# A change to a kernel

A Trainium2 kernel in raw Bass for eight cores. Each change is traced through the code before it is run; then its result is given, and at the end why.

## The inputs

From the reference program:

~~~python
D_MODEL = 2048
BATCH = 1
SEQ = 128
DEPTH = 1
DEC_BATCH = 1
DEC_SEQ = 512
PAST_LEN = 128
GRID_W = 64
D_A = 1024
H_B = 32
HEAD_DIM = 64
D_B = H_B * HEAD_DIM
LORA_W = 96
LORA_A = 96
LORA_G = 256
N_DIR = 2
PEER_HEADS = 8
N_KEYS = 128
N_EXPERTS = N_KEYS * N_KEYS
D_KEY = 256
HALF_KEY = D_KEY // 2
PEER_TOPK = 16
TOKEN_BLOCK = 128
RMS_EPS = 1e-6
GN_EPS = 64e-5
IN_WIDTHS = (D_A, D_A, D_A, D_B, D_B, D_B, LORA_W, LORA_W, LORA_A, LORA_A, LORA_G, D_MODEL, D_MODEL)
D_IN = 3 * D_A + 3 * D_B + 2 * LORA_W + 2 * LORA_A + LORA_G + 2 * D_MODEL
kernel_name = "hybrid_conv_rwkv7_peer_prefix_dit"
_drawn_inputs = setup_inputs
def setup_inputs(seed: int = 0) -> dict:
    key = jax.random.key(seed)
    ks = iter(jax.random.split(key, 32))
    nrm = lambda shape, s: jax.random.normal(next(ks), shape, jnp.float32) * s
    L = DEPTH
    return {
        "x_prompt": nrm((BATCH, SEQ, D_MODEL), 1.0),
        "x_sample": nrm((DEC_BATCH, DEC_SEQ, D_MODEL), 1.0),
        "state_rwkv": nrm((DEC_BATCH, L, N_DIR, H_B, HEAD_DIM, HEAD_DIM), 0.5),
        "c": nrm((DEC_BATCH, D_MODEL), 1.0),
        "c_ctx": nrm((D_MODEL,), 1.0),
        "w_ada": nrm((L, D_MODEL, 6 * D_MODEL), 0.5 * D_MODEL ** -0.5),
        "b_ada": nrm((L, 6 * D_MODEL), 0.01),
        "norm1_g": 1.0 + nrm((L, D_MODEL), 0.1),
        "norm2_g": 1.0 + nrm((L, D_MODEL), 0.1),
        "w_in": nrm((L, D_MODEL, D_IN), D_MODEL ** -0.5),
        "conv_w": nrm((L, 3, D_A), 0.5),
        "w_out_a": nrm((L, D_A, D_MODEL), D_A ** -0.5),
        "w0": nrm((L, N_DIR, D_B), 1.0),
        "w_up": nrm((L, N_DIR, LORA_W, D_B), 0.5 * LORA_W ** -0.5),
        "a0": nrm((L, N_DIR, D_B), 0.1),
        "a_up": nrm((L, N_DIR, LORA_A, D_B), 0.5 * LORA_A ** -0.5),
        "g_up": nrm((L, LORA_G, D_B), LORA_G ** -0.5),
        "k_k": 0.85 + nrm((L, D_B), 0.05),
        "k_a": 1.0 + nrm((L, D_B), 0.05),
        "r_k": nrm((L, H_B, HEAD_DIM), 0.1),
        "ln_g": 1.0 + nrm((L, D_B), 0.1),
        "ln_b": nrm((L, D_B), 0.01),
        "w_o": nrm((L, D_B, D_MODEL), D_B ** -0.5),
        "w_mix": nrm((L, D_MODEL, D_MODEL), D_MODEL ** -0.5),
        "w_q": nrm((L, D_MODEL, PEER_HEADS * D_KEY), D_MODEL ** -0.5),
        "sub_keys": nrm((L, 2, PEER_HEADS, N_KEYS, HALF_KEY), HALF_KEY ** -0.5),
        "u_tab": nrm((L, N_EXPERTS, D_MODEL), D_MODEL ** -0.5),
        "v_tab": nrm((L, N_EXPERTS, D_MODEL), 0.5),
        "final_g": 1.0 + nrm((D_MODEL,), 0.1),
    }
def setup_inputs(seed=0):
    import zlib
    import numpy as np
    out = dict(_drawn_inputs(seed))
    spreads = {}
    factors = {'state_rwkv': 8.0, 'b_ada': 2.871, 'k_k': 26.677, 'ln_g': 4.888, 'ln_b': 47.477}
    for name, (base, spread) in spreads.items():
        noise = np.random.default_rng([zlib.crc32(name.encode()), seed]).standard_normal(out[name].shape)
        drawn = base * np.exp(spread * noise) if base else spread * noise
        out[name] = __import__('jax').numpy.asarray(drawn.astype(out[name].dtype))
    for name, factor in factors.items():
        out[name] = (out[name] * factor).astype(out[name].dtype)
    return out
~~~

## The kernel

This version passes the check below. Parts that the changes do not touch are left out, as marked.

~~~python
from contextlib import ExitStack
import numpy as np
import concourse.bass as bass
from concourse import mybir
F32 = mybir.dt.float32
F32R = mybir.dt.float32r
U32 = mybir.dt.uint32
ALU = mybir.AluOpType
ACT = mybir.ActivationFunctionType
AX = mybir.AxisListType
P = 128
N_CORES = 8
# ... lines 13 to 20 left out
HEAD = 64
# ... lines 22 to 25 left out
TOPK = 16
# ... lines 27 to 45 left out
UNITS = 2 * PAIRS
N_GROUPS = NJ // PAIRS
# ... lines 48 to 50 left out
class WeightStream:
    def __init__(self, nc, ctx, name, dram):
# ... lines 53 to 59 left out
        self.used = nc.alloc_semaphore(name + "_used")
# ... lines 61 to 64 left out
    def split_hi(self, act, r, slot):
# ... lines 66 to 68 left out
        act.activation(self.hi[:, slot, :], self.raw[:, slot, :], ACT.Copy).then_inc(self.hi_done, 1)
# ... lines 70 to 73 left out
    def products(self, pe, r, slot, out, x_hi, x_lo, columns):
        pe.wait_ge(self.lo_done, 2 * r + slot + 1)
        for k in range(UK):
            w_hi = self.hi[:, slot, k * P:(k + 1) * P]
            w_lo = self.lo[:, slot, k * P:(k + 1) * P]
            for n, (w, x) in enumerate(((w_hi, x_hi), (w_hi, x_lo), (w_lo, x_hi))):
                for bank, t0, t1 in columns:
                    last = pe.matmul(out[:, bank, 0:t1 - t0], w, x[:, slot * UK + k, t0:t1],
# ... lines 82 to 84 left out
def mod_tile(dve, m, tile, cond_rows, mod, prod, done, count):
    for g in range(2):
        if count + g:
            dve.wait_ge(done, count + g)
        dve.tensor_tensor_reduce(prod, tile, cond_rows[:, g, :], 1.0, 0.0, ALU.mult, ALU.add, mod[:, m, g:g + 1]
                                 ).then_inc(done, 1)
def modulation(nc, io, mod, cond_rows):
# ... lines 92 to 96 left out
    with ExitStack() as ctx:
        sb = lambda name, *shape: ctx.enter_context(nc.sbuf_tensor("m_" + name, [P, *shape], F32))
        sem = lambda name: nc.alloc_semaphore("m_" + name)
# ... lines 100 to 107 left out
        cond_done, part_done, copied, turned, mod_done, tile_done = (
            sem("cond_done"), sem("part"), sem("copied"), sem("turned"), sem("done"), sem("tile"))
# ... lines 110 to 127 left out
        def _(act):
# ... lines 129 to 131 left out
            for i in range(N):
# ... lines 133 to 135 left out
                act.activation(sums[:, i % 2, :], ps[:, i % 2, :], ACT.Copy).then_inc(copied, 1)
        @block.vector
        def _(dve):
# ... lines 139 to 156 left out
            dve.tensor_tensor(early, early, bias[:, 0:MOD_EARLY, None].to_broadcast((P, MOD_EARLY, 2)), ALU.add)
# ... lines 158 to 181 left out
def norm(nc, io, name, x, gain, scale, shift, out_hi, out_lo, x_dram):
    with ExitStack() as ctx:
        sb = lambda n, *shape: ctx.enter_context(nc.sbuf_tensor(name + n, [P, *shape], F32))
        sem = lambda n: nc.alloc_semaphore(name + n)
# ... lines 186 to 201 left out
        def _(act):
# ... lines 203 to 211 left out
            for k in range(KT):
                act.wait_ge(shifted, len(GROUPS) * (k + 1))
                act.activation(out_hi[:, k, :], out[:, k % 2, :], ACT.Copy).then_inc(hi_done, 1)
# ... lines 215 to 228 left out
        def _(dve):
            dve.wait_ge(loaded, 48)
            dve.tensor_scalar(amp[:], scale, 1.0, None, ALU.add).then_inc(amp_done, 1)
# ... lines 232 to 237 left out
            for k in range(KT):
# ... lines 239 to 242 left out
                for col, t0, t1 in GROUPS:
                    dve.tensor_scalar(out[:, k % 2, t0:t1], out[:, k % 2, t0:t1], amp[:, k, col:col + 1],
                                      shift[:, k, col:col + 1], ALU.mult, ALU.add).then_inc(shifted, 1)
# ... lines 246 to 250 left out
def in_scan_order(kind):
    bank, first, end = kind[-1]
# ... lines 253 to 255 left out
    return ((None, None, slice(0, n)), (bank, backward(x1, x1 + GRID_W), slice(n, n + GRID_W)),
            (bank, backward(own, own + OWN_S), slice(n + GRID_W, n + N_OWN)))
def project(nc, io, name, dram, tiles, x_hi, x_lo, late=None):
    with ExitStack() as ctx:
        sem = lambda n: nc.alloc_semaphore(name + n)
# ... lines 261 to 295 left out
        def _(act):
            for slot in range(2):
                ws.split_hi(act, 0, slot)
            for r in range(N):
# ... lines 300 to 307 left out
                for bank, src, dst in in_scan_order(columns):
                    if bank is None and len(columns) == 2:
                        last = act.activation(halves(out[:, s, dst]), ps[:, s, :, 0:HALF], func)
                    elif bank is None:
                        last = act.activation(out[:, s, dst], ps[:, s, 0, dst], func)
                    else:
                        last = act.activation(out[:, s, dst], ps[:, s, bank, src], func)
# ... lines 315 to 320 left out
        def _(dve):
# ... lines 322 to 331 left out
            if late:
# ... lines 333 to 335 left out
                dve.tensor_tensor(rest, rest, bias[:, MOD_EARLY:, None].to_broadcast((P, N_LATE, 2)), ALU.add)
TOK = 64
NS, NCH = 6, 12
CH_X0, CH_X1, CH_OWN_A, CH_Y, CH_OWN_B = range(7, 12)
STEPS_IN_CHAIN = 7
# ... lines 341 to 348 stand in the diff
OUT_STACKS = (4, 5)
WITH_READ = ((CH_X1, 0), (CH_OWN_A, 1), (CH_OWN_B, 2))
PREP_PE = ("w0", "w1", "a0", "a1", "sq0", "sq1", "cum00", "cum01", "cum10", "cum11")
PREP_ACT = ("square0", "square1", "sg0", "sg1", "aa0", "aa1", "log0", "log1", "root0", "root1",
# ... lines 353 to 359 stand in the diff
    return c // 2 - OUT_STACKS[0]
def state_of(c):
    return c if c < STEPS_IN_CHAIN else STEPS_IN_CHAIN
def rwkv(nc, io, s_stored):
    W = UNITS * HEAD
    with ExitStack() as ctx:
        def sb(name, *shape, dt=F32):
            return ctx.enter_context(nc.sbuf_tensor("r_" + name, [P, *shape], dt))
        sem = lambda name: nc.alloc_semaphore("r_" + name)
        masks, causal = sb("masks", LEVELS_DONE + 1, TOK), sb("causal", 2, TOK)
        ident, eye64 = sb("ident", P), sb("eye64", TOK)
        lm, head_ones, par = sb("lm", 2 * TOK), sb("head_ones", P), sb("par", NJ, 4)
# ... lines 372 to 376 left out
        aa, em, e_l, e_h = sb("aa", PAIRS, NV), sb("em", PAIRS, NCH, 2, TOK), sb("e_l", PAIRS, N_OUT), sb("e_h", 2, PAIRS, NCH)
        sg = sb("sg", NS, W)
        root = lambda p: em[:, p].rearrange("p c m t -> p (c m t)")[:, 0:NV]
        a_t, b_t, k_t = sb("a_t", PAIRS, NV), sb("b_t", PAIRS, NV), sb("k_t", PAIRS, NV)
        r_t, rkd = sb("r_t", 2, PAIRS, N_OUT), sb("rkd", PAIRS, N_OUT)
# ... lines 382 to 388 stand in the diff
        s_hat, z, s_a = sb("s_hat", 2, PAIRS, HEAD), sb("z", PAIRS, HEAD), sb("s_a", PAIRS, HEAD)
        from_b, s_out = sb("from_b", 4, PAIRS, HEAD), sb("s_out", PAIRS, HEAD)
        hop, c_q, c_stay = sb("hop", PAIRS, N_SUMS), sb("c_q", PAIRS, N_SUMS), sb("c_stay", PAIRS, 4)
        c_a, c_b = sb("c_a", PAIRS, 4), sb("c_b", PAIRS, 4)
        picked = sb("picked", 2, PAIRS, 2, NO)
        bank = ctx.enter_context(nc.psum_tensor("r_bank", [P, 6, 512], F32))
# ... lines 395 to 401 left out
        ml_done, xt_part, xt_ready, x_ready = sem("ml"), sem("xt_part"), sem("xt"), sem("x")
        mx_out, mx_in, add_out = sem("mx_out"), sem("mx_in"), sem("add_out")
# ... lines 404 to 411 left out
        after = lambda names, i, name: len(names) * i + names.index(name) + 1
# ... lines 413 to 417 left out
        half = lambda f: slice(f * TOK, (f + 1) * TOK)
        cols = lambda c: slice(c * TOK, (c + 1) * TOK)
        out_cols = lambda c: slice((c - CH_X1) * TOK, (c - CH_X1 + 1) * TOK)
# ... lines 421 to 423 left out
        PH = ((0, 0), (0, 1), (1, 0), (1, 1))
        HALF_V = NV // 2
        aux_low = aux[:, :, 0:HALF_V]
        pq_first = lambda s: 4 if s % 2 == 0 else 2
# ... lines 428 to 438 stand in the diff
                if i >= 2:
                    pe.wait_ge(sel_in, i - 1)
                if i:
                    wait_act(pe, i - 1, "em11")
            else:
                wait_act(pe, i, "sg0")
            for s in W_STACKS[n]:
                place = aux[:, s % 4 // 2, (s % 2) * W:(s % 2 + 1) * W].rearrange("p (a n) -> p a n", a=PAIRS)
# ... lines 447 to 476 left out
        def turn_pe(pe, i, s):
# ... lines 478 to 484 left out
            for k, src in enumerate((b_t, k_t, kv, a_t)):
                if s >= PQ_STACKS and k < K_V:
                    continue
                for p in range(PAIRS):
                    of = src[:, p, 1, s * P:(s + 1) * P] if k == K_V else src[:, p, s * P:(s + 1) * P]
                    last = pe.transpose(bank[:, k // 2, (k % 2) * W + p * P:(k % 2) * W + (p + 1) * P], of, ident[:])
            last.then_inc(t_out, 1)
        def products_pe(pe, i, s):
# ... lines 493 to 500 left out
            for p in range(PAIRS):
                for h in range(2):
                    for c in chunks_of(s):
                        f = c % 2
                        pe.matmul(bank[half(f), 2 + h, p * TOK:(p + 1) * TOK], k_t[half(h), p, cols(c)], a_t[half(h), p, cols(c)],
                                  start=True, stop=True)
            for n, left in enumerate((b_t, k_t)):
                for p in range(PAIRS):
                    for h in range(2):
                        for c in chunks_of(s) if s in OUT_STACKS else ():
                            f, t0 = c % 2, (1 + n) * P + p * TOK
                            pe.matmul(bank[half(f), 2 + h, t0:t0 + TOK], left[half(h), p, cols(c)],
                                      r_t[half(h), i % 2, p, out_cols(c)], start=True, stop=True)
            for p in range(PAIRS):
                for h in range(2):
                    for c in chunks_of(s):
                        last = pe.matmul(bank[half(c % 2), 4 + h, p * TOK:(p + 1) * TOK], b_t[half(h), p, cols(c)], a_t[half(h), p, cols(c)],
                                         start=True, stop=True)
            last.then_inc(b_out, 1)
        def first_w_pe(pe, i, n):
# ... lines 521 to 526 left out
            for s in (2 * n, 2 * n + 1):
                for p, h in PH:
                    for c in chunks_of(s):
                        f, at = c % 2, (s % 2) * W + unit(p, h).start
                        last = pe.matmul(bank[half(f), 4 + n % 2, at:at + HEAD], ka[half(f), s, q_of(p, h), :],
                                         tok[half(f), s, K_V, unit(p, h)], start=True, stop=True)
            last.then_inc(w_out, 1)
        def bonus_pe(pe, i):
            pe.wait_ge(w_in, N_W * (i + 1))
            for p in range(PAIRS):
                for slot in range(2):
                    at = slot * UNITS + 2 * p
                    last = pe.matmul(bank[:, 4, at:at + 2], rkd[:, p, slot * P:(slot + 1) * P], head_ones[:, 0:P:HEAD],
                                     start=True, stop=True)
            last.then_inc(bonus_out, 1)
# ... lines 542 to 578 stand in the diff
                pe.wait_ge(g_in, NS * i + s - 1)
            for p, h in PH:
                for c in chunks_of(s):
                    f = c % 2
                    place = bank[half(f), s % 2, :].rearrange("p (k n) -> p k n", k=2)[:, :, unit(p, h)]
                    last = pe.matmul(place, xt[half(f), s, q_of(p, h), :], tok[half(f), s, K_A:K_W + 1, unit(p, h)],
                                     start=True, stop=True)
            last.then_inc(g_out, 1)
# ... lines 587 to 598 stand in the diff
            tk = lambda f, k, p, h: tok[half(f), s, k, unit(p, h)]
            with_state = lambda f: 2 * s + f < STEPS_IN_CHAIN or 2 * s + f == CH_X1
            with_sum = lambda f: 2 * s + f <= CH_X1
            for p in range(PAIRS) if s < PQ_STACKS else ():
                for f, h in ((0, 0), (1, 1), (0, 1), (1, 0)):
# ... lines 604 to 613 left out
            for c, n in WITH_READ:
                if c // 2 == s:
                    f = c % 2
                    for p, h in PH:
                        place = (aux[half(h), 1, n * P + p * TOK:n * P + (p + 1) * TOK] if f else
                                 pq_bank(s, 1)[half(h), p * TOK:(p + 1) * TOK])
# ... lines 620 to 643 left out
        def outputs_pe(pe, i):
# ... lines 645 to 649 left out
            for p in range(PAIRS):
                for c, n in WITH_READ:
                    for h in range(2):
                        at = slot_of(c) * P + p * HEAD
                        last = pe.matmul(O_BANKS[h][half(c % 2), at:at + HEAD], read_t[half(h), n, p, :], state[c](h, p),
# ... lines 655 to 665 left out
        def prepare_act(act, k, i):
# ... lines 667 to 690 left out
            if k >= 6:
# ... lines 692 to 695 left out
                flat = em[:, p].rearrange("p c m t -> p c (m t)")
                if n == 0:
                    act.activation(by_half(flat[:, 0:8]), aux[:].rearrange("p a (s t) -> p a s t", t=P), ACT.Exp, scale=DECAY_RATE
                                   ).then_inc(prep_act, 1)
                else:
                    four = aux[:, :, 0:2 * P].rearrange("p a (s t) -> p a s t", t=P)
                    act.activation(by_half(flat[:, 8:12]), four, ACT.Exp, scale=DECAY_RATE)
                    act.activation(e_l[:, p].rearrange("p (s a t) -> p a s t", a=2, t=TOK), four[:, :, :, 0:TOK],
# ... lines 704 to 709 left out
        def turn_act(act, i, s):
            act.wait_ge(t_out, NS * i + s + 1)
            if s < PQ_STACKS:
                act.activation(tok[:, s, K_B:K_W].rearrange("p k n -> p (k n)"), bank[:, 0:2].rearrange("p a n -> p (a n)"), ACT.Copy
                               ).then_inc(tok_in, 1)
            else:
                act.activation(tok[:, s, K_V:K_W].rearrange("p k n -> p (k n)"), bank[:, 1], ACT.Copy).then_inc(tok_in, 1)
            act.wait_ge(b_out, NS * i + s + 1)
            act.activation(m[:, s].rearrange("p (h a) t -> p h (a t)", a=2), bank[:, 4:6, 0:P], ACT.Copy).then_inc(m_in, 1)
        def first_w_act(act, i, n):
            act.wait_ge(w_out, N_W * i + n + 1)
            act.activation(tok[:, 2 * n:2 * n + 2, K_W, :], bank[:, 4 + n % 2].rearrange("p (s n) -> p s n", s=2), ACT.Copy
# ... lines 722 to 737 stand in the diff
                act.activation(tok[:, s, K_A:K_W + 1].rearrange("p k n -> p (k n)"), bank[:, s % 2], ACT.Copy).then_inc(g_in, 1)
            for slot in range(2):
                act.wait_ge(ro_out, 2 * i + 1 + slot)
                act.activation(o_tok[:, slot], (pq_bank(OUT_STACKS[1], 1) if slot else aux[:, 0])[:, 0:W], ACT.Copy).then_inc(o_in, 1)
        def select_act(act, i):
# ... lines 743 to 745 left out
            act.activation(picked[:, i % 2], SEL_BANK.rearrange("p (a s t) -> p a s t", a=PAIRS, s=2)[:, :, :, 0:NO],
                           ACT.Copy).then_inc(sel_in, 1)
        def prepare_dve(dve, k, i):
# ... lines 749 to 755 left out
            if k in (7, 9):
                p = (k - 7) // 2
                chunks = lambda t: t.rearrange("p (c t) -> p c t", t=TOK)
# ... lines 759 to 763 left out
        def finish_prepare_dve(dve, i):
            step = lambda instruction: instruction.then_inc(prep_dve, 1)
            chunks = lambda t: t.rearrange("p (c t) -> p c t", t=TOK)
            for p in range(PAIRS):
                wait_pool(dve, i, f"kd{p}")
                step(dve.tensor_tensor(chunks(k_t[:, p]), chunks(aa[:, p]), em[:, p, :, 0, :], ALU.mult))
                step(dve.scalar_tensor_tensor(rkd[:, p], r_in[:, p], param(PAIRS * i + p, 3), aa[:, p, CH_X1 * TOK:],
                                              ALU.mult, ALU.mult))
            step(dve.reciprocal(e_h[:, i % 2], em[:, :, :, 0, TOK - 1]))
        def products_dve(dve, i, s):
            dve.wait_ge(b_out, NS * i + s + 1)
            first = dve.tensor_tensor(ka[:, s].rearrange("p (h a) t -> p h a t", a=2),
                                      bank[:, 2:4, 0:P].rearrange("p h (a t) -> p h a t", a=2),
                                      causal[:, 0, None, None, :].to_broadcast((P, 2, PAIRS, TOK)), ALU.mult)
# ... lines 778 to 780 left out
            dve.tensor_tensor(brkr[:, s - OUT_STACKS[0]].rearrange("p h k a t -> p h (k a) t"),
                              bank[:, 2:4, P:3 * P].rearrange("p h (k t) -> p h k t", t=TOK),
                              causal[:, 1, None, None, :].to_broadcast((P, 2, 2 * PAIRS, TOK)), ALU.mult).then_inc(set_in, 1)
        def bonus_dve(dve, i):
            dve.wait_ge(bonus_out, i + 1)
            by = lambda t: t.rearrange("p o (u v) -> p o u v", v=HEAD)
            scale = bank[:, 4, 0:2 * UNITS].rearrange("p (o u) -> p o u", u=UNITS)[:, :, :, None]
            dve.tensor_tensor(by(bonus[:]), by(tok[:, OUT_STACKS[0]:, K_V, :]), scale.to_broadcast((P, 2, UNITS, HEAD)), ALU.mult
                              ).then_inc(bonus_in, 1)
        def first_inverse_dve(dve, i, b):
            stacks, at = BATCHES[b], batch_stacks(b)
# ... lines 792 to 815 stand in the diff
            c, n = 2 * s, 2 if 2 * s + 1 < STEPS_IN_CHAIN else 1
            dve.tensor_tensor(pt[:, state_of(c):state_of(c) + n], by(pq_pair(s)[:, 0:n, 0:P]),
                              eye64[:, None, None, :].to_broadcast((P, n, PAIRS, HEAD)), ALU.add).then_inc(pt_in, 1)
            n = 2 if c + 1 < N_SUMS else 1
            if s == 0:
# ... lines 821 to 824 left out
        def finish_carry_dve(dve, i):
# ... lines 826 to 831 left out
            r_of = r_t[:, i % 2].rearrange("p a (n t) -> p n a t", t=TOK)
            dve.tensor_tensor(read_t[:, 0], pq_bank(OUT_STACKS[0], 1)[:, 0:P].rearrange("p (a t) -> p a t", a=PAIRS),
                              r_of[:, 0], ALU.add)
            dve.tensor_tensor(read_t[:, 1:3], aux[:, 1, P:3 * P].rearrange("p (n a t) -> p n a t", a=PAIRS, t=TOK),
                              r_of[:, 1:4:2], ALU.add).then_inc(read_in, 1)
        def chain_dve(dve, i, c):
            now, to = CHAIN_BANK[:, 0:P].rearrange("p (a v) -> p a v", a=PAIRS), (c + 1) % 2
            dve.wait_ge(step_out, STEPS_IN_CHAIN * i + c + 1)
            if c % 2:
                for p in range(PAIRS):
                    last = dve.scalar_tensor_tensor(s_hat[:, to, p, :], now[:, p], hop[:, p, c:c + 1], qs[:, c, p, :], ALU.mult, ALU.add)
# ... lines 843 to 849 left out
            dve.tensor_tensor(z[:], now, qs[:, c], ALU.add).then_inc(z_done, 1)
# ... lines 851 to 857 left out
            for p in range(PAIRS):
                last = dve.scalar_tensor_tensor(s_hat[:, to, p, :], z[:, p, :], c_stay[:, p, n:n + 1], from_b[:, n, p, :], ALU.mult, ALU.add)
            last.then_inc(step_in, 1)
            for p in range(PAIRS):
                if n:
                    last = dve.scalar_tensor_tensor(s_a[:, p, :], z[:, p, :], c_a[:, p, n:n + 1], s_a[:, p, :], ALU.mult, ALU.add)
# ... lines 864 to 866 left out
            if c == 0:
                dve.wait_ge(final_part, i + 1)
                dve.tensor_tensor(s_out[:], s_out[:], qs[:, CH_X1], ALU.add).then_inc(s_final, 1)
        def outputs_dve(dve, i):
# ... lines 871 to 874 left out
            for h in range(2):
                out = by_pair(o_tok[half(1)])[:, :, :, h, :]
                dve.tensor_tensor(out, out, place(h, half(1)), ALU.add)
                out = by_pair(o_tok[half(0)])[:, 0, :, h, :]
                last = dve.tensor_tensor(out, out, place(h, half(0))[:, 0], ALU.add)
            last.then_inc(o_added, 1)
        def inverse_pool(pool, i, prep):
            for level in range(1, LEVELS_DONE + 1):
                for b, stacks in enumerate(BATCHES):
# ... lines 884 to 890 stand in the diff
                if level == 2:
                    coefficients_pool(pool, i)
                if level in (4, 5):
                    prep(level - 4)
# ... lines 895 to 931 left out
        def _(pe):
# ... lines 933 to 942 left out
            for i in range(N_GROUPS):
                more = i + 1 < N_GROUPS
                inverse_pe(pe, i, lambda n: PREP_STEPS[PREP_AT[n]](pe, i + 1) if more and n in PREP_AT else None)
# ... lines 946 to 950 left out
                for s in range(STEPS_IN_CHAIN):
                    chain_pe(pe, i, s)
                    if more and s < NS:
                        turn_pe(pe, i + 1, s)
                        products_pe(pe, i + 1, s)
                    elif more:
                        first_w_pe(pe, i + 1, 0)
                outputs_pe(pe, i)
                if more:
# ... lines 960 to 962 left out
                if more:
                    bonus_pe(pe, i + 1)
        @block.scalar
        def _(act):
# ... lines 967 to 974 left out
            for i in range(N_GROUPS):
                more = i + 1 < N_GROUPS
                inverse_act(act, i, lambda n: prepare_act(act, PREP_AT[n], i + 1) if more and n in PREP_AT else None)
                solve_act(act, i)
                if more:
# ... lines 980 to 985 left out
        def _(dve):
# ... lines 987 to 993 left out
            dve.tensor_scalar(par[:, :, 2:3], par[:, :, 1:2], -1.0, 1.0, ALU.mult, ALU.add).then_inc(ready, 1)
            dve.memset(eps[:], KK_EPS).then_inc(ready, 1)
            dve.memset(c_q[:], 1.0).then_inc(ready, 1)
            dve.tensor_scalar(lm[:, 0:TOK], causal[:, 1], -0.5, None, ALU.add).then_inc(ready, 1)
            dve.tensor_scalar(lm[:, TOK:], causal[:, 0], -1.0, 0.5, ALU.mult, ALU.add).then_inc(ready, 1)
            dve.wait_ge(ready, READY)
            for k in range(len(PREP_STEPS)):
                prepare_dve(dve, k, 0)
# ... lines 1002 to 1008 stand in the diff
                more = i + 1 < N_GROUPS
                inverse_dve(dve, i, lambda n: prepare_dve(dve, PREP_AT[n], i + 1) if more and n in PREP_AT else None)
                for s in range(PQ_STACKS):
                    carry_dve(dve, i, s)
                    if s == 2 and more:
                        dve.wait_ge(bonus_out, i + 1)
                        finish_prepare_dve(dve, i + 1)
                finish_carry_dve(dve, i)
                for s in range(STEPS_IN_CHAIN):
                    chain_dve(dve, i, s)
# ... lines 1019 to 1025 stand in the diff
        @block.gpsimd
        def _(pool):
            pool.wait_ge(const_loaded, 16 * CONSTS)
            pool.wait_ge(ready, READY)
            for k in range(2):
# ... lines 1031 to 1034 left out
        def _(sync):
# ... lines 1036 to 1044 left out
            for f in range(2):
                const(causal[half(f)], io["r_causal"][0:TOK, :, 0:TOK])
                const(eye64[half(f)], io["ident"][0:TOK, 0:TOK])
                const(masks[half(f)], io["r_masks"][0:TOK, 0:LEVELS_DONE + 1, 0:TOK])
# ... lines 1049 to 1087 left out
def finish_rwkv(nc, io, gd, y):
    PIECES = ((0, 6), (6, 12), (12, 16))
    with ExitStack() as ctx:
        sb = lambda s, *shape: ctx.enter_context(nc.sbuf_tensor("f_" + s, [P, *shape], F32))
        sem = lambda s: nc.alloc_semaphore("f_" + s)
# ... lines 1093 to 1139 left out
        def _(dve):
# ... lines 1141 to 1146 left out
            for n, (other, op) in enumerate(((root[:], ALU.mult), (gain[:, :, None].to_broadcast((P, NJ, NO)), ALU.mult),
                              (shift[:, :, None].to_broadcast((P, NJ, NO)), ALU.add), (bonus, ALU.add))):
# ... lines 1149 to 1153 left out
class WeightRing:
    SLOTS = 4
    def __init__(self, nc, ctx, dram):
# ... lines 1157 to 1159 left out
        self.used = nc.alloc_semaphore("own_w_used")
# ... lines 1161 to 1172 left out
    def product(self, pe, r, out, x, n, first=0, tiles=KT):
# ... lines 1174 to 1179 left out
def norm_own(nc, io, name, x, n, groups, gain, scale, shift, out, x_dram=None, out_dram=None, stored=None, ws=None):
    QUARTERS, KQ = 4, KT // 4
    with ExitStack() as ctx:
        sb = lambda s, *shape: ctx.enter_context(nc.sbuf_tensor(name + s, [P, *shape], F32))
        sem = lambda s: nc.alloc_semaphore(name + s)
# ... lines 1185 to 1225 left out
        def _(dve):
            dve.wait_ge(loaded, 48)
            if scale is not None:
                dve.tensor_scalar(amp[:], scale, 1.0, None, ALU.add).then_inc(amp_done, 1)
# ... lines 1230 to 1247 left out
            for i, (col, t0, t1) in enumerate(groups):
                dve.wait_ge(step, 2 + i)
                dve.tensor_tensor(out[:, :, t0:t1], out[:, :, t0:t1],
                                  shift[:, :, col:col + 1].to_broadcast((P, KT, t1 - t0)), ALU.add).then_inc(step, 1)
def conv_own(nc, io, ws, h, z_out):
    with ExitStack() as ctx:
        sb = lambda s, *shape: ctx.enter_context(nc.sbuf_tensor("a_" + s, [P, *shape], F32))
        sem = lambda s: nc.alloc_semaphore("a_" + s)
# ... lines 1256 to 1284 left out
        def _(pe):
            for j in range(ZT):
                for s in range(3):
# ... lines 1288 to 1290 left out
                    ws.product(pe, 3 * j + s, ps[:, j % 2, s, 0:n], h, n).then_inc(ws.used, 1)
        @block.scalar
        def _(act):
            for j in range(ZT):
# ... lines 1295 to 1297 left out
                act.activation(c[:, j % 2, 0:width(j)], ps[:, j % 2, 0, 0:width(j)], ACT.Copy).then_inc(c_copied, 1)
        @block.vector
        def _(dve):
            dve.wait_ge(consts_loaded, 32)
            for j in range(ZT):
# ... lines 1303 to 1312 left out
                for i, (tap, t, src, count) in enumerate(taps_of(j)):
                    dve.wait_ge(conv_done, STEPS * j + 1 + i)
                    dve.scalar_tensor_tensor(out[:, t:t + count], zj[:, src:src + count], taps[:, j, tap:tap + 1],
                                             out[:, t:t + count], ALU.mult, ALU.add).then_inc(conv_done, 1)
# ... lines 1317 to 1319 left out
def gates_own(nc, io, ws, h, z, gated_a, gate_b, gd):
    UNITS = 5
    with ExitStack() as ctx:
        sem = lambda s: nc.alloc_semaphore("g_" + s)
# ... lines 1324 to 1332 left out
        def _(pe):
            for i in range(KT // 2):
# ... lines 1335 to 1339 left out
                for s in range(2):
                    if i:
                        pe.wait_ge(sig_done, 4 * (i - 1) + 2 * (s + 1))
                    for e in (1, 2):
                        ws.product(pe, UNITS * i + 2 * s + e, ps[:, s, e, 0:WIDE], h, WIDE).then_inc(ws.used, 1)
            pe.wait_ge(sig_done, 2 * KT)
            for e in range(2):
                ws.product(pe, UNITS * KT // 2 + e, ps[:, e, 1, 0:WIDE], h, WIDE).then_inc(ws.used, 1)
        @block.scalar
        def _(act):
            for n in range(KT):
                i, s = divmod(n, 2)
                ws.wait_used(act, UNITS * i + 2 * s + 3)
# ... lines 1353 to 1356 left out
            for e in range(2):
                ws.wait_used(act, UNITS * KT // 2 + e + 1)
# ... lines 1359 to 1365 left out
def merge_own(nc, io, ws, y, gated_a, gate_b, merged):
    with ExitStack() as ctx:
        sem = lambda s: nc.alloc_semaphore("mg_" + s)
# ... lines 1369 to 1379 left out
        def _(pe):
            for n in range(KT):
                if n >= 2:
                    pe.wait_ge(gated, n - 1)
                ws.product(pe, n, ps[:, n % 2, 0:WIDE], y, WIDE).then_inc(ws.used, 1)
        @block.vector
        def _(dve):
            for n in range(KT):
# ... lines 1388 to 1390 left out
                dve.tensor_tensor(merged[:, n, 0:NO], merged[:, n, 0:NO], gated_a[:, n, :], ALU.add).then_inc(summed, 1)
def mix_own(nc, io, ws, merged, gate1, x1):
    with ExitStack() as ctx:
        sem = lambda s: nc.alloc_semaphore("mx_" + s)
# ... lines 1395 to 1403 left out
        def _(pe):
            for n in range(KT):
                if n >= 2:
                    pe.wait_ge(added, 2 * (n - 1))
                ws.product(pe, n, ps[:, n % 2, 0:WIDE], merged, WIDE).then_inc(ws.used, 1)
        @block.vector
        def _(dve):
            dve.wait_ge(x_loaded, 16)
            for n in range(KT):
                ws.wait_used(dve, n + 1)
                for col, t0, t1 in OWN_GROUPS:
                    dve.scalar_tensor_tensor(x1[:, n, t0:t1], ps[:, n % 2, t0:t1], gate1[:, n, col:col + 1],
                                             x1[:, n, t0:t1], ALU.mult, ALU.add).then_inc(added, 1)
def top_experts(nc, io, ws, h2, picks):
    H = PEER_HEADS
    LOWEST = -3.4e38
    NB = 1
    with ExitStack() as ctx:
        tok = lambda n, *shape, dt=F32: ctx.enter_context(nc.sbuf_tensor("t_" + n, [NO, *shape], dt))
        sem = lambda n: nc.alloc_semaphore("t_" + n)
# ... lines 1424 to 1449 left out
        def _(pe):
# ... lines 1451 to 1458 left out
            for r in range(2 * H):
                if r >= 2:
                    pe.wait_ge(q_copied, r - 1)
                ws.product(pe, r, q_ps[:, r % 2, 0:WIDE], h2, WIDE).then_inc(ws.used, 1)
# ... lines 1463 to 1469 left out
        def _(act):
            for r in range(2 * H):
# ... lines 1472 to 1475 left out
                act.activation(q[:, half, :], q_ps[:, half, 0:NO], ACT.Copy).then_inc(q_copied, 1)
# ... lines 1477 to 1479 left out
                act.activation(scores[:, half, 0], s_ps[0:NO, half, 0:N_KEYS], ACT.Copy).then_inc(s_copied, 1)
# ... lines 1481 to 1484 left out
        def _(dve):
            STEPS = 20
            def body(i):
                done, used = [0], [0]
# ... lines 1489 to 1492 left out
                def after_steps():
                    wait_apart(step, STEPS * i + done[0])
# ... lines 1495 to 1525 left out
                dve.wait_ge(step, STEPS * i + done[0])
# ... lines 1527 to 1531 left out
                dve.wait_ge(step, STEPS * i + done[0])
                dve.tensor_copy(top[:], cand[:, :, 0:TOPK]).then_inc(shifted, 1)
                finish(dve.tensor_copy(ab_f[:], ab[:]))
                dve.wait_ge(step, STEPS * i + done[0])
                flat = (NO, NB * TOPK, TOPK)
# ... lines 1537 to 1541 left out
                dve.wait_ge(step, STEPS * i + done[0])
# ... lines 1543 to 1546 left out
                dve.wait_ge(step, STEPS * i + done[0])
# ... lines 1548 to 1551 left out
                dve.wait_ge(step, STEPS * i + done[0])
                finish(dve.reciprocal(total[:], total[:]))
                dve.wait_ge(step, STEPS * i + done[0])
                finish(dve.tensor_tensor(res[:, 2], res[:, 2], total[:, :, None].to_broadcast((NO, NB, TOPK)), ALU.mult))
                dve.wait_ge(step, STEPS * i + done[0])
# ... lines 1557 to 1561 left out
def experts_own(nc, io, h2, picks, x1, gate2):
    SLOTS = 4
    HALF_D = D // 2
    with ExitStack() as ctx:
        sb = lambda s, *shape, dt=F32: ctx.enter_context(nc.sbuf_tensor("e_" + s, [P, *shape], dt))
        sem = lambda s: nc.alloc_semaphore("e_" + s)
# ... lines 1568 to 1653 left out
        def _(act):
            act.wait_ge(turned, 1)
            act.activation(weights[:], o_ps[:, 1, 0:NO], ACT.Copy).then_inc(weights_ready, 1)
            act.wait_ge(h_turned, 1)
            for half in range(2):
                act.activation(h_hi[:, half * HALF_D:(half + 1) * HALF_D], h_ps[:, half, :], ACT.Copy).then_inc(hi_done, 1)
# ... lines 1660 to 1664 left out
            for c in range(4):
                act.activation(out_rows[:, c * 512:(c + 1) * 512], o_ps[0:NO, c, :], ACT.Copy).then_inc(out_copied, 1)
        @block.vector
        def _(dve):
            flat = lambda n: picks[:, n].rearrange("p h k -> p (h k)")
            dve.tensor_scalar(ids_f[:], flat(0), float(N_KEYS), None, ALU.mult).then_inc(ids_done, 1)
            dve.wait_ge(ids_done, 1)
            dve.tensor_tensor(ids_f[:], ids_f[:], flat(1), ALU.add).then_inc(ids_done, 1)
# ... lines 1673 to 1691 left out
            for t in range(NO):
                dve.wait_ge(u_loaded[t % SLOTS], 16 * (t // SLOTS + 1))
                for half in range(2):
# ... lines 1695 to 1697 left out
                    dve.tensor_tensor_reduce(prod[:], u[:, t % SLOTS, half * HALF_D:(half + 1) * HALF_D], h_ps[:, half, :],
                                             1.0, 0.0, ALU.mult, ALU.add, score[:, t, half:half + 1]).then_inc(scored, 1)
# ... lines 1700 to 1710 left out
            dve.tensor_tensor(x1, x1, out[:], ALU.add).then_inc(added, 1)
# ... lines 1712 to 1714 left out
def program(nc, io):
    y_stored, state_stored = nc.alloc_semaphore("y_stored"), nc.alloc_semaphore("state_stored")
    with ExitStack() as outer:
# ... lines 1718 to 1748 left out
        with (nc.sbuf_tensor("h2", [P, KT, WIDE], F32) as h2,
              nc.sbuf_tensor("picks", [NO, 3, PEER_HEADS, TOPK], F32) as picks):
# ... lines 1751 to 1769 left out
    before, after = max(p - 1, 0), min(p + OWN_P, T_PROMPT - 1)
# ... lines 1771 to 1773 left out
    first, last = float(core > 0), float(core < N_CORES - 1)
# ... lines 1775 to 1797 left out
def layout(x_prompt, x_sample, state_rwkv, c, c_ctx, w_ada, b_ada, norm1_g, norm2_g, w_in, conv_w,
# ... lines 1799 to 1825 left out
    level = lambda l: (i[:, None] >> (l + 1) == i >> (l + 1)) & (i[:, None] >> l & 1 == 0) & (i >> l & 1 == 1)
# ... lines 1827 to 1864 left out
~~~

## The check

Each version is built for the chip and then run in the instruction-level simulator with its race detector on. The run must end, and the outputs must be finite and agree with the reference within bounds. A version can fail by a data race, a semaphore race, a deadlock, NaN or inf, wrong values, a read of memory that it has not written, or a refusal by the build. The simulator fills memory that was never written with NaN and refuses most reads of bytes that still belong to an earlier tile.

## Change 1, to the kernel above

~~~diff
--- before.py
+++ after.py
@@ -341,8 +341,8 @@
 N_STATES, N_SUMS = 8, 9
 K_B, K_K, K_V, K_A, K_W = range(5)
 W_STACKS = ((0, 1, 2, 3), (4, 5))
-BATCHES = ((0, 1, 2), (3, 4, 5))
-BATCH = len(BATCHES[0])
+BATCHES = ((0, 1), (2, 3), (4, 5))
+NB, BATCH = len(BATCHES), len(BATCHES[0])
 PQ_STACKS = 5
 N_W = NS // 2
 LEVELS_DONE = 5
@@ -353,7 +353,7 @@
             "em00", "em01", "em10", "em11", "rate0", "rate1")
 PREP_DVE = ("kk0", "kk1", "a_t0", "b_t0", "r_t0", "a_t1", "b_t1", "r_t1", "k_t0", "rkd0", "k_t1", "rkd1", "e_h")
 PREP_POOL = ("aa_kk0", "aa_kk1", "kd0", "kd1")
-PREP_AT = {0: 0, 2: 1, 4: 2, 6: 3, 8: 4, 9: 5, 11: 6, 12: 7, 13: 8, 15: 9}
+PREP_AT = {0: 0, 3: 1, 6: 2, 9: 3, 12: 4, 14: 5, 17: 6, 18: 7, 20: 8, 23: 9}
 def chunks_of(s):
     return 2 * s, 2 * s + 1
 def slot_of(c):
@@ -382,7 +382,7 @@
         tok = sb("tok", NS, 5, W)
         ka, m = sb("ka", NS, UNITS, TOK), sb("m", NS, UNITS, TOK)
         brkr = sb("brkr", 2, 2, 2, PAIRS, TOK)
-        m_l = sb("m_l", 2, BATCH, UNITS, TOK)
+        m_l = sb("m_l", NB, BATCH, UNITS, TOK)
         x, xt, t_sb = sb("x", NS, UNITS, TOK), sb("xt", NS, UNITS, TOK), sb("t_sb", NS, UNITS, TOK)
         pt, qs = sb("pt", N_STATES, PAIRS, HEAD), sb("qs", N_SUMS, PAIRS, HEAD)
         read_t, o_tok, bonus = sb("read_t", len(WITH_READ), PAIRS, TOK), sb("o_tok", 2, W), sb("bonus", 2, W)
@@ -428,11 +428,8 @@
         pq_bank = lambda s, f: bank[:, pq_first(s) + f]
         pq_pair = lambda s: bank[:, pq_first(s):pq_first(s) + 2]
         batch_stacks = lambda b: slice(BATCHES[b][0], BATCHES[b][-1] + 1)
-        def pair_of(level, product, b):
-            n = (4 * (level - 1) + 2 * product + b) % 3
-            return bank[:, 2 * n:2 * n + 2].rearrange("p a n -> p (a n)")
-        def in_pair(level, product, b):
-            return pair_of(level, product, b)[:, 0:BATCH * W]
+        def bank_of(product, b):
+            return bank[:, NB * product + b]
         def decay_low_pe(pe, i, n):
             if n == 0:
                 pe.wait_ge(k_loaded, 16 * 3 * PAIRS * (i + 1))
@@ -542,37 +539,37 @@
         def inverse_pe(pe, i, prep):
             for level in range(1, LEVELS_DONE + 1):
                 for b, stacks in enumerate(BATCHES):
-                    done = 2 * (level - 1) + b
-                    pe.wait_ge(x_ready, 10 * i + done + 1)
-                    pe.wait_ge(ml_done, 10 * i + done + 1)
+                    done = NB * (level - 1) + b
+                    pe.wait_ge(x_ready, NB * LEVELS_DONE * i + done + 1)
+                    pe.wait_ge(ml_done, NB * LEVELS_DONE * i + done + 1)
                     if level == 1:
                         pe.wait_ge(tok_in if b == 0 else set_in, NS * (i + 1))
                     for s in stacks:
                         for q in range(UNITS):
                             for f in range(2):
                                 at = ((s % BATCH) * UNITS + q) * TOK
-                                last = pe.matmul(pair_of(level, 0, b)[half(f), at:at + TOK], m_l[half(f), b, s % BATCH, q, :],
+                                last = pe.matmul(bank_of(0, b)[half(f), at:at + TOK], m_l[half(f), b, s % BATCH, q, :],
                                                  x[half(f), s, q, :], start=True, stop=True)
                     last.then_inc(mx_out, 1)
-                    prep(4 * (level - 1) + b)
+                    prep(2 * NB * (level - 1) + b)
                 for b, stacks in enumerate(BATCHES):
-                    done = 2 * (level - 1) + b
+                    done = NB * (level - 1) + b
                     if level == 1 and b == 0:
                         pe.wait_ge(bonus_in, i + 1)
                         pe.wait_ge(w_in, N_W * (i + 1))
-                    pe.wait_ge(mx_in, 10 * i + done + 1)
+                    pe.wait_ge(mx_in, NB * LEVELS_DONE * i + done + 1)
                     for s in stacks:
                         for q in range(UNITS):
                             for f in range(2):
                                 at = ((s % BATCH) * UNITS + q) * TOK
-                                last = pe.matmul(pair_of(level, 1, b)[half(f), at:at + TOK], t_sb[half(f), s, q, :], xt[half(f), s, q, :],
+                                last = pe.matmul(bank_of(1, b)[half(f), at:at + TOK], t_sb[half(f), s, q, :], xt[half(f), s, q, :],
                                                  start=True, stop=True)
                     last.then_inc(add_out, 1)
-                    prep(4 * (level - 1) + 2 + b)
+                    prep(2 * NB * (level - 1) + NB + b)
         def solve_pe(pe, i, s):
             b = s // BATCH
             if s % BATCH == 0:
-                pe.wait_ge(xt_ready, 12 * i + 11 + b)
+                pe.wait_ge(xt_ready, NB * (LEVELS_DONE + 1) * i + NB * LEVELS_DONE + b + 1)
             if s < 2:
                 pe.wait_ge(w_in, N_W * (i + 1))
             else:
@@ -587,12 +584,11 @@
         def carry_pe(pe, i, s):
             pe.wait_ge(g_in, NS * i + s + 1)
             if s == 0:
+                pe.wait_ge(xt_ready, NB * (LEVELS_DONE + 1) * (i + 1))
                 if i + 1 < N_GROUPS:
                     wait_act(pe, i + 1, "em11")
                 elif i:
                     pe.wait_ge(sel_in, i)
-            if s == 1:
-                pe.wait_ge(xt_ready, 12 * i + 12)
             if s >= 2:
                 pe.wait_ge(pt_in, PQ_STACKS * i + s - 1)
                 pe.wait_ge(q_in, PQ_STACKS * i + s - 1)
@@ -722,16 +718,16 @@
                            ).then_inc(w_in, 1)
         def inverse_act(act, i, prep):
             for level in range(1, LEVELS_DONE + 1):
-                for b in range(2):
-                    done = 2 * (level - 1) + b
-                    act.wait_ge(mx_out, 10 * i + done + 1)
+                for b in range(NB):
+                    done = NB * (level - 1) + b
+                    act.wait_ge(mx_out, NB * LEVELS_DONE * i + done + 1)
                     if level > 1:
-                        act.wait_ge(add_out, 10 * i + done - 1)
-                    act.activation(t_sb[:, batch_stacks(b)].rearrange("p s q t -> p (s q t)"), in_pair(level, 0, b), ACT.Copy
+                        act.wait_ge(add_out, NB * LEVELS_DONE * i + done + 1 - NB)
+                    act.activation(t_sb[:, batch_stacks(b)].rearrange("p s q t -> p (s q t)"), bank_of(0, b), ACT.Copy
                                    ).then_inc(mx_in, 1)
-                    prep(4 * (level - 1) + b)
-                for b in range(2):
-                    prep(4 * (level - 1) + 2 + b)
+                    prep(2 * NB * (level - 1) + b)
+                for b in range(NB):
+                    prep(2 * NB * (level - 1) + NB + b)
         def solve_act(act, i):
             for s in range(NS):
                 act.wait_ge(g_out, NS * i + s + 1)
@@ -792,24 +788,24 @@
             shape = (P, len(stacks), UNITS, TOK)
             dve.wait_ge(m_in, NS * i + stacks[-1] + 1)
             dve.tensor_tensor(xt[:, at], m[:, at], masks[:, 0, None, None, :].to_broadcast(shape), ALU.mult).then_inc(xt_part, 1)
-            dve.wait_ge(xt_part, 2 * i + b + 1)
+            dve.wait_ge(xt_part, NB * i + b + 1)
             dve.tensor_tensor(xt[:, at], xt[:, at], eye64[:, None, None, :].to_broadcast(shape), ALU.add).then_inc(xt_ready, 1)
-            dve.wait_ge(xt_ready, 12 * i + b + 1)
+            dve.wait_ge(xt_ready, NB * (LEVELS_DONE + 1) * i + b + 1)
             flat = lambda t: t[:, at].rearrange("p s q t -> p (s q t)")
             dve.transpose(flat(x), flat(xt)).then_inc(x_ready, 1)
         def inverse_dve(dve, i, prep):
             for level in range(1, LEVELS_DONE + 1):
-                for b in range(2):
-                    prep(4 * (level - 1) + b)
-                for b in range(2):
-                    done, at = 2 * (level - 1) + b, batch_stacks(b)
+                for b in range(NB):
+                    prep(2 * NB * (level - 1) + b)
+                for b in range(NB):
+                    done, at = NB * (level - 1) + b, batch_stacks(b)
                     flat = lambda t: t[:, at].rearrange("p s q t -> p (s q t)")
-                    dve.wait_ge(add_out, 10 * i + done + 1)
-                    dve.tensor_tensor(flat(xt), flat(xt), in_pair(level, 1, b), ALU.add).then_inc(xt_ready, 1)
+                    dve.wait_ge(add_out, NB * LEVELS_DONE * i + done + 1)
+                    dve.tensor_tensor(flat(xt), flat(xt), bank_of(1, b), ALU.add).then_inc(xt_ready, 1)
                     if level < LEVELS_DONE:
-                        dve.wait_ge(xt_ready, 12 * i + 2 + done + 1)
+                        dve.wait_ge(xt_ready, NB * (LEVELS_DONE + 1) * i + NB + done + 1)
                         dve.transpose(flat(x), flat(xt)).then_inc(x_ready, 1)
-                    prep(4 * (level - 1) + 2 + b)
+                    prep(2 * NB * (level - 1) + NB + b)
         def carry_dve(dve, i, s):
             dve.wait_ge(pq_out, PQ_STACKS * i + s + 1)
             by = lambda t: t.rearrange("p f (a v) -> p f a v", a=PAIRS)
@@ -884,7 +880,7 @@
                     if level == 1:
                         pool.wait_ge(m_in, NS * i + stacks[-1] + 1)
                     else:
-                        pool.wait_ge(mx_out, 10 * i + 2 * (level - 2) + b + 1)
+                        pool.wait_ge(mx_out, NB * LEVELS_DONE * i + NB * (level - 2) + b + 1)
                     n = len(stacks)
                     pool.tensor_tensor(m_l[:, b, 0:n], m[:, batch_stacks(b)],
                                        masks[:, level, None, None, :].to_broadcast((P, n, UNITS, TOK)), ALU.mult).then_inc(ml_done, 1)
@@ -1002,7 +998,7 @@
             finish_prepare_dve(dve, 0)
             for s in range(NS):
                 products_dve(dve, 0, s)
-            for b in range(2):
+            for b in range(NB):
                 first_inverse_dve(dve, 0, b)
             bonus_dve(dve, 0)
             for i in range(N_GROUPS):
@@ -1019,7 +1015,7 @@
                     if more and s < NS:
                         products_dve(dve, i + 1, s)
                 outputs_dve(dve, i)
-                for b in range(2) if more else ():
+                for b in range(NB) if more else ():
                     first_inverse_dve(dve, i + 1, b)
                 if more:
                     bonus_dve(dve, i + 1)
~~~

### Trace

**Step 1. Hunks in order.**
- Constants: three batches of two stacks, `NB = 3`, `BATCH = 2`.
- `PREP_AT`: the keys are re-spaced, the same ten prep steps.
- `m_l`: shape `(2,3,…)` becomes `(3,2,…)`.
- `bank_of(product, b)` replaces the rotating bank pairs: banks 0-2 and 3-5.
- `inverse_pe`, `solve_pe`: counts on `x_ready`, `ml_done`, `mx_in`, `xt_ready`, and prep slots.
- `carry_pe`: the `xt_ready` wait moves from s == 1 to s == 0.
- `inverse_act`: `mx_out`, `add_out`, copies to `t_sb`.
- `first_inverse_dve`, `inverse_dve`: `xt_part`, `xt_ready`, `add_out`, slots.
- `inverse_pool`: the `mx_out` count.
- Two DVE call loops use `range(NB)`.

**Step 2. Shapes and space.** The turn code puts `p * P` blocks inside `W`, and `W = UNITS * HEAD` with `UNITS = 2 * PAIRS`. `aux_low`, `picked` and `param(PAIRS * i + p, …)` fit PAIRS = 2, so UNITS = 4 and W = 256. A batch is then 2 × 4 × 64 = 512 fp32 per partition, exactly one 2 KiB bank. In `at = ((s % BATCH) * UNITS + q) * TOK` the largest value is 7 × 64 = 448, ending at 512. For stacks (2,3) and (4,5), `s % 2` gives 0 and 1. `bank` has six banks, and the largest index is 3·1 + 2 = 5. `m_l` holds six stack entries before and after, 6 KiB, so SBUF does not grow. The ACT copy takes `[P,512]` into a flattened `t_sb` slice of 2·4·64 = 512, and the DVE add has the same widths. Pool writes `m_l[:, b, 0:2]` from SBUF only, so it touches no PSUM. These operands are legal.

**Step 3. Names.** Does module `NB = 3` disturb `top_experts`, which uses `NB * TOPK`? That function sets `NB = 1` itself, so its body and nested functions see the local name.

**Step 4. Counts per group.**
- `x_ready`: 3 from `first_inverse_dve`, then 3 at each of levels 1 to 4, giving 15. The PE waits for 15i + 3(level−1) + b + 1. Level 1, b=0 is 1; level 3, b=1 is 8, the second transpose made at level 2 (3+3+2). Level 5, b=2 is 15.
- `ml_done`, `mx_out`, `mx_in`, `add_out`: 15 each, in order of level and batch on one engine each.
- `xt_ready`: 3 + 15 = 18. In `inverse_dve` the wait is 18i + 3 + done + 1: level 1, b=0 is 4, level 4, b=2 is 15; both are the add just issued. `solve_pe` waits for 18i + 15 + b + 1: 16, 17, 18 at s = 0, 2, 4, which are the level 5 adds.
- `xt_part`: 3 per group, wait 3i + b + 1.
- Group 1 starts at 15, 18 and 3, matching these totals. Each semaphore's printed increments come from one engine.

**Step 5. Banks at level 1.** Bank 0 last held turn or solve data. PE waits `tok_in` for NS(i+1) at b = 0, which covers ACT's reads of banks 0 and 1. At b=1, `set_in` covers DVE's reads of banks 2 and 3 before b = 2 writes bank 2. Second product: b=0 writes bank 3, already covered, and before it come `bonus_in` and `w_in`, covering banks 4 and 5 for the bonus and first-W reads. Is the read of `m` from banks 4:6 over? `x_ready` follows DVE's wait on `m_in`, and that follows ACT's read. `outputs_dve` precedes `first_inverse_dve` on DVE, so its PSUM reads precede `x_ready` as well.

**Step 6. Banks between levels.** At level 2, b=0, PE overwrites bank 0. Its reader was ACT's copy at level 1, b=0; PE waited for that `mx_in` before the second product. PE overwrites bank 3 at level 2 after `x_ready` 4, which follows the DVE add that read bank 3 at level 1. Batches 1 and 2 behave the same with their own counts. While ACT reads bank b, PE is writing another bank; DVE reads bank 3+b only after that batch's `add_out`. No two engines share a bank at once.

**Step 7. SBUF reuse.** `t_sb` for batch b is rewritten at level l after `add_out` ≥ 15i + 3(l−1) + b + 1 − 3, the previous level's second product of the same batch. Level 2, b=2: done = 5, wait 3, correct. The first level relies on `mx_out`, which comes after the previous group's matmuls; the Trainium skill states that matmuls complete in program order. `m_l[b]` is rewritten after `mx_out` 15i + 3(l−2) + b + 1, its own reader. At level 1 the pool waits `m_in` of the new group, which follows `b_out` from PE, later than the last level 5 matmul. `xt` is added to after `add_out`, its reader; `x` is overwritten later still, after the first product.

**Step 8. Leaving the inverse.** Level 5 leaves product 1 in banks 3, 4, 5. `solve_pe` writes banks 0 and 1; their ACT reads were covered by `mx_in` for b=0 and b=1. `carry_pe` s=0 uses `pq_first` = 4, banks 4 and 5, read by the adds of b=1 and b=2. Under the old s == 1 wait this would be open, but the moved line waits for `NB * (LEVELS_DONE + 1) * (i + 1)` = 18(i+1), all three adds. At s=1 banks 2 and 3 are then free: bank 2 by `mx_in`, bank 3 by the same 18.

**Step 9. Can the re-spaced prep close a cycle?** Old slot 0 of a product was its first batch and slot 1 its last. Old keys 0,2,4,6,8,9,11,12,13,15 mean (L1 p0 first), (L1 p1 first), (L2 p0 first), (L2 p1 first), (L3 p0 first), (L3 p0 last), (L3 p1 last), (L4 p0 first), (L4 p0 last), (L4 p1 last). New keys 0,3,6,9,12,14,17,18,20,23 over six slots per level name the same places, with last now b=2. DVE step 7 runs at the start of level 4; pool's `prep(0)` follows its level 4 masks, which need `mx_out` of level 3 only. DVE step 9 runs after the level 4 adds; pool's `prep(1)` needs `mx_out` of level 4, which needs no level 4 add. The bodies of most prep steps are left out, but no printed wait turns back on itself.

**Step 10. First trip.** PE L1 b=0 needs `x_ready` 1 and `ml_done` 1, from `first_inverse_dve` and pool behind `m_in`. `bonus_dve` follows the three first inverses and needs only `bonus_pe`, issued before the inverse for later groups. The `add_out` waits on DVE come after. No engine waits on work behind itself.

**Step 11. Weighing.** No fault is found in the printed lines. The riskiest access is `carry_pe` at s = 0 writing banks 4 and 5 just read by the level 5 adds, closed by `pe.wait_ge(xt_ready, NB * (LEVELS_DONE + 1) * (i + 1))`. What remains is a stale count in lines left out. The forecast is that the version passes.

Verdict before the run: it passes the check (chance of passing: 90 in 100).

### Result

The version passed the check.

## Why change 1 passed

A near version failed with a data race:

~~~text
RaceCondition: Single-core race (core 0)
READ(r_xt) without proper synchronization with prior op WRITE(r_xt) which is DVE instruction #578, but this READ is only synchronized with DVE instructions through #576.
Prior Instruction I-16829 : DVE TensorTensor wait:S[r_add_out]>=3 out=[dt.float32@r_xt_set:[[1536, 128], [1, 512]]] in=[dt.float32@r_xt_set:[[1536, 128], [1, 512]], dt.float32@r_bank_set+1536:[[3072, 128], [1, 512]]] op=AluOpType.add  update:S[r_xt]++1
Current Instruction I-16831 : DVE StreamTranspose wait:S[r_xt]>=6 out=[dt.float32@r_x_set:[[1536, 128], [1, 512]]] in=[dt.float32@r_xt_set:[[1536, 128], [1, 512]]]  update:S[r_x]++1
~~~

From that version to this one:

~~~diff
--- before.py
+++ after.py
@@ -799,5 +799,5 @@
                     prep(2 * NB * (level - 1) + b)
                 for b in range(NB):
-                    done, at = 2 * (level - 1) + b, batch_stacks(b)
+                    done, at = NB * (level - 1) + b, batch_stacks(b)
                     flat = lambda t: t[:, at].rearrange("p s q t -> p (s q t)")
                     dve.wait_ge(add_out, NB * LEVELS_DONE * i + done + 1)
~~~

One place to break was the batch count inside `inverse_dve`. Each level now adds three `xt_ready` increments, on top of three from `first_inverse_dve`, so in the first group the transpose must wait for 3 + `done` + 1 with `done = NB * (level - 1) + b`. At level 2, b=0, `done` is 3. The add waits `add_out` ≥ 4, and the transpose waits `xt_ready` ≥ 7, which is that add's own increment.

The near version kept `2 * (level - 1) + b`, so `done` was 2. Its message shows the two waits that this gives, each one short: the add waits `S[r_add_out]>=3` and reads `r_bank_set+1536`, which is bank 3, batch 0. The transpose waits `S[r_xt]>=6`, a count already reached by the last add of level 1. It therefore read `xt` with nothing ordering it behind the add, "only synchronized with DVE instructions through #576" against a write that is #578.

The rule comes from the message and the Trainium skill's page "VectorE: DVE Perf Modes": one DVE instruction behind another needs a semaphore wait or an explicit drain for a read after a write, and the DRAIN that follows every DVE op does not supply it. The same short count would also let the add read bank 3 before the level 2 product (not run as a separate failure).

The trace in hindsight. Step 4 decided it: it recounted `xt_ready` as 18 per group and found the transpose's wait to be "the add just issued", 4 at level 1, b=0 and 15 at level 4, b=2. Step 8's remark "Under the old s == 1 wait this would be open" rests on the order of `solve_pe` and `carry_pe` calls, which is left out; it is not run. Step 5 leans on the left-out lines of `products_dve` for `set_in`, and step 9 on the left-out prep bodies. The pass settles for the checker the doubts about stale counts and cycles in those lines; it settles nothing about the chip.

To carry over. When a loop is split into more batches, recompute every semaphore count derived from the batch number on every engine, and check that a same-engine wait reaches the increment of the write just issued rather than an earlier one.
